# Forward pass of a 256-token hybrid layer stack with streamed weights

A Trainium2 kernel in Tile, and a series of changes to it. Each change is traced through the code, then its result is given.

The kernel carries 256 tokens of width 1024, as two 128-row tiles, through retention, MLP, recurrent, latent-attention, gated feed-forward and mixed-attention segments. Weights arrive in the fixed order of `STREAM`: `pump` loads them ahead into six `raw` buffers, and ScalarE and VectorE split most blocks into a high and a low float32r part in seven `hl` buffers. TensorE multiplies these parts into PSUM banks from `pp` (four slots) and `accp` (one slot for each tag), and VectorE sums the partial products out of the banks. Short follow-up steps are queued through `then` and traced when `get` or `front` calls `flush`, while `boundary` interleaves the end of one segment with the normalisation, the transposes and the start of the next. Tile derives waits from the tile accesses and gives out pool slots at first writes.

## The inputs

The reference program's inputs, by name, type and shape:

~~~text
x: float32 [1, 256, 1024]
positions: int32 [1, 256]
ret_w_in: float32 [2, 1024, 6144]
ret_gn_g: float32 [2, 2048]
ret_w_o: float32 [2, 2048, 1024]
lru_w_in: float32 [1, 1024, 2560]
lru_conv_w: float32 [1, 4, 1280]
lru_conv_b: float32 [1, 1280]
lru_w_a: float32 [1, 10, 128, 128]
lru_b_a: float32 [1, 1280]
lru_w_x: float32 [1, 10, 128, 128]
lru_b_x: float32 [1, 1280]
lru_lam: float32 [1, 1280]
lru_w_o: float32 [1, 1280, 1024]
mla_w_in: float32 [1, 1024, 704]
mla_q_norm: float32 [1, 384]
mla_kv_norm: float32 [1, 256]
mla_w_uq: float32 [1, 384, 1536]
mla_w_ukv: float32 [1, 256, 2048]
mla_w_o: float32 [1, 1024, 1024]
ln_g: float32 [4, 2, 1024]
ln_b: float32 [4, 2, 1024]
mlp_w1: float32 [4, 1024, 4096]
mlp_w2: float32 [4, 4096, 1024]
ffn1_norm_2: float32 [1, 1024]
ffn1_w1_2: float32 [1, 1024, 2816]
ffn1_w3_2: float32 [1, 1024, 2816]
ffn1_w2_2: float32 [1, 2816, 1024]
mix_norm_2: float32 [1, 1024]
w_in_2: float32 [1, 1024, 8192]
b_gate_2: float32 [1, 2048]
q_norm_2: float32 [1, 128]
k_norm_2: float32 [1, 128]
rel_bias_2: float32 [32, 24]
w_branch_a_2: float32 [1, 512, 1024]
w_branch_b_2: float32 [1, 1024, 1024]
w_out_2: float32 [1, 1024, 1024]
ffn2_norm_2: float32 [1, 1024]
ffn2_w1_2: float32 [1, 1024, 2816]
ffn2_w3_2: float32 [1, 1024, 2816]
ffn2_w2_2: float32 [1, 2816, 1024]
final_norm_2: float32 [1024]
~~~

## The kernel

This version passes the check below. Parts that the changes do not touch are left out, as marked.

~~~python
from contextlib import ExitStack
import numpy as np
import concourse.bass as bass
import concourse.tile as tile
from concourse import mybir
from concourse._compat import with_exitstack
F32 = mybir.dt.float32
F32R = mybir.dt.float32r
I32 = mybir.dt.int32
AF = mybir.ActivationFunctionType
ALU = mybir.AluOpType
AX = mybir.AxisListType
PSUM = bass.MemoryType.PSUM
DRAM = bass.MemoryType.DRAM
P = 128
S = 256
D = 1024
KD = D // P
ALPHA = 8.0 ** 0.25
LN_EPS = 1e-5
RMS_EPS = 1e-6
DFF = 4096
DFF2 = 2816
NEG = -1e30
PI = float(np.nextafter(np.float32(np.pi), np.float32(0)))
MAGIC = 12582912.0
DMA_AHEAD = 8
SPLIT_AHEAD = 5
RAW_BUFS = 6
HL_BUFS = 7
CMAX = 1024
FRONT = 6
TAIL = {("mlp", 0): 4, ("mlp", 1): 4, ("mlp", 2): 4, ("mlp", 3): 6, ("ffn", 1): 4, ("ffn", 2): 4}
MLP_LAG = 8
FFN_LAG = 5
MIX_B = (0, 2, 1)
LRU_STEPS = ("R0 G0 R1 G1 V0 V1 g1 R2 g0 V2 C0 S0 D0 C1 F0 R3 V3 C2 S1 D1 W0 F1 S2 R4 "
             "V4 C3 D2 G2 S3 D3 g2 F2 G4 C4 S4 D4 g4 W1 G3 g3 F3 F4 W2 W3 W4").split()
MLA_STEPS = ("k0 X0 v0 r0 r1 q0 p0 p1 q1 S0 S1 S2 N0 N1 k1 q2 N2 T0 r2 T1 V0 S3 T2 p2 N3 V1 v1 S4 N4 "
             "V2 q3 r3 T3 S5 T4 p3 N5 V3 o0 V4 T5 S6 N6 o1 V5 T6 S7 N7 V6 o2 T7 o3 V7").split()
MIX_STEPS = (
# ... lines 42 to 51 left out
def _stream():
    out = []
    def add(seg, name, layer, r0, kk, runs):
        out.append((seg, name, layer, r0, kk, tuple(runs)))
    def mlp(i):
        seg = f"mlp{i}"
        nf = DFF // P
        for j in range(nf + MLP_LAG):
            if j < nf:
                add(seg, "mlp_w1", i, 0, KD, [(j * P, P)])
            if j >= MLP_LAG:
                add(seg, "mlp_w2", i, (j - MLP_LAG) * P, 1, [(0, D)])
    def ret(j):
        seg = f"ret{j}"
        def proj(h):
            for part in "vgqk" if h == 0 else "vqkg":
                if part in "vg":
                    for c in range(4):
                        add(seg, "ret_w_in", j, c * 256, 2, [(2048 * (1 + "vg".index(part)) + h * 512, 512)])
                else:
                    for c in range(2):
                        add(seg, "ret_w_in", j, 0, KD, [("qk".index(part) * 1024 + h * 256 + c * P, P)])
        def wo(h):
            for c in range(4):
                add(seg, "ret_w_o", j, (4 * h + c) * P, 1, [(0, D)])
        proj(0)
        for h in range(1, 4):
            proj(h)
            wo(h - 1)
        wo(3)
    def lru():
        for step, j in LRU_STEPS:
            j = int(j)
            for c in range(2):
# ... lines 86 to 89 left out
                elif step == "W":
                    add("lru", "lru_w_o", 0, (2 * j + c) * P, 1, [(0, D)])
    def mla():
        for w, blocks in (((384, 320), (3, 3, 2)), ((0, 384), (2, 2, 2, 2))):
            for c, kk in enumerate(blocks):
# ... lines 95 to 110 left out
        for k in range(4, KD):
            add("mla", "mla_w_o", 0, k * P, 1, [(0, D)])
    def ffn(n):
        seg = f"ffn{n}"
        nf = DFF2 // P
        lag = FFN_LAG
        for j in range(nf + lag):
            if j < nf:
                add(seg, f"ffn{n}_w1_2", 0, 0, KD, [(j * P, P)])
                add(seg, f"ffn{n}_w3_2", 0, 0, KD, [(j * P, P)])
            if j >= lag:
                add(seg, f"ffn{n}_w2_2", 0, (j - lag) * P, 1, [(0, D)])
    def mix():
        o1 = 4608
        bproj = [(n, c) for n in MIX_B for c in range(4)]
        for n, c in bproj:
            add("mix", "w_in_2", 0, c * 256, 2, [(o1 + n * 512, 512)])
        for u, *k in MIX_STEPS:
            if u not in "qkvgAB" or k[0] in "ab":
                continue
            k = [int(c) for c in k]
            if u in "qk":
                p, g = k
                add("mix", "w_in_2", 0, 0, KD, [("qk".index(u) * 1536 + g * 512 + p * P, P)])
            elif u == "v":
                p, c = k
                add("mix", "w_in_2", 0, c * 256, 2,
                    [(3072 + g * 512 + p * P, P) for g in range(3)])
            elif u == "g":
                f, b = k
                add("mix", "w_in_2", 0, 0, KD, [(6144 + b * 1024 + f * P, P)])
            else:
                n = "ab"[u == "B"]
                add("mix", f"w_branch_{n}_2", 0, 0, 4 if u == "A" else 8, [(k[0] * P, P)])
        for k in range(KD):
            add("mix", "w_out_2", 0, k * P, 1, [(0, D)])
# ... lines 147 to 158 left out
STREAM = _stream()
SEGS = []
# ... lines 161 to 163 left out
LRU_WHOLE = (0, 1, 2)
WHOLE = {n for n, e in enumerate(STREAM) if e[1] == "lru_w_o" and e[3] // (2 * P) in LRU_WHOLE}
def _width(e):
    return e[4] * sum(w for _, w in e[5])
VEC = {}
# ... lines 169 to 174 left out
NVEC = _c
# ... lines 176 to 183 left out
def _consts():
# ... lines 185 to 199 left out
    c["invm"] = np.tile(inv, 4)[:, None]
    c["turn"] = np.eye(P)[np.arange(P) ^ 32]
    c["sgn"] = np.tile(np.repeat([-1.0, 1.0], 32), 2)[:, None]
# ... lines 203 to 207 left out
    sg = np.tile([-1.0, 1.0], 64)
# ... lines 209 to 225 left out
COFF, CARR, CHOT = _consts()
@with_exitstack
def kernel_body(ctx, tc, d, out, dbg=None):
# ... lines 229 to 231 left out
    const = ctx.enter_context(tc.tile_pool(name="const", bufs=1))
    rawp = ctx.enter_context(tc.tile_pool(name="rawp", bufs=RAW_BUFS))
    hlp = ctx.enter_context(tc.tile_pool(name="hlp", bufs=HL_BUFS))
    xp = ctx.enter_context(tc.tile_pool(name="xp", bufs=2))
    xtp = ctx.enter_context(tc.tile_pool(name="xtp", bufs=1))
    gbp = ctx.enter_context(tc.tile_pool(name="gbp", bufs=1))
    sm = ctx.enter_context(tc.tile_pool(name="sm", bufs=4))
    accp = ctx.enter_context(tc.tile_pool(name="accp", bufs=1, space=PSUM))
    pp = ctx.enter_context(tc.tile_pool(name="pp", bufs=4, space=PSUM))
    drp = ctx.enter_context(tc.tile_pool(name="drp", bufs=1, space=DRAM))
    def stt(o, a, s, b, op0, op1):
        nv.scalar_tensor_tensor(out=o, in0=a, scalar=s, in1=b, op0=op0, op1=op1)
    def tt(o, a, b, op, eng=None):
        (eng or nv).tensor_tensor(out=o, in0=a, in1=b, op=op)
    def ts2(o, a, s1, s2, op0, op1):
        nv.tensor_scalar(out=o, in0=a, scalar1=s1, scalar2=s2, op0=op0, op1=op1)
    def ts1(o, a, s1, op0):
        nv.tensor_scalar(out=o, in0=a, scalar1=s1, scalar2=None, op0=op0)
    def act(o, i, f, **kw):
        ns.activation(out=o, in_=i, func=f, **kw)
    def mm(o, a, b, start, stop):
        nt.matmul(out=o, lhsT=a, rhs=b, start=start, stop=stop)
    MUL, ADD, SUB, MAX = ALU.mult, ALU.add, ALU.subtract, ALU.max
    def psb(name="pp"):
        return pp.tile([P, 512], F32, tag="pp", name=name)
    def split(src, h, l):
        ns.copy(out=h, in_=src)
        tt(l, src, h.bitcast(F32), SUB)
    seg_off = {}
# ... lines 261 to 264 left out
    st = {"i": 0, "dma": 0, "split": 0, "base": 0, "pin": False, "raw": {}, "hl": {},
          "late": None, "soon": 0, "whole": [], "ahead": SPLIT_AHEAD, "then": []}
    NS = len(STREAM)
    def pump(i):
        n_dma, n_split = min(i + DMA_AHEAD, NS), min(i + st["ahead"], NS)
        n_split = min(n_split, st["base"] + HL_BUFS)
        while True:
            k = st["dma"]
            held = [st["split"]] + st["whole"] + [n for n, _ in st["late"] or ()]
            if k < n_dma and k - min(held) < RAW_BUFS:
                c = _width(STREAM[k])
                t = rawp.tile([P, CMAX], F32, tag="raw", name="raw")
                src = d["w_" + STREAM[k][0]][offs[k]:offs[k] + P * c]
                nc.sync.dma_start(out=t[:, :c], in_=src.rearrange("(p c) -> p c", p=P))
                st["raw"][k] = t
                st["dma"] += 1
                continue
            k = st["split"]
            if k >= n_split:
                break
            if k not in st["raw"]:
                if k >= i:
                    break
                low_next(1)
                continue
            c = _width(STREAM[k])
            t = st["raw"].pop(k)
            if k in WHOLE:
                st["hl"][k] = t[:, :c]
                st["whole"].append(k)
                st["split"] += 1
                continue
            hl = hlp.tile([P, 2, CMAX], F32R, tag="hl", name="hl")
            ns.copy(out=hl[:, 0, :c], in_=t[:, :c])
            low = (hl[:, 1, :c], t[:, :c], hl[:, 0, :c].bitcast(F32), SUB)
            if st["late"] is None or k < st["soon"]:
                tt(*low)
            else:
                st["late"].append((k, low))
            st["hl"][k] = hl
            st["split"] += 1
    def then(f, *a):
        st["then"].append((f, a))
    def flush():
# ... lines 309 to 328 left out
    def get(name):
        i = st["i"]
        e = STREAM[i]
        assert e[1] == name, (i, e, name)
        if not st["pin"]:
            st["base"] = i
        pump(i + 1)
        flush()
        st["i"] += 1
        hl = st["hl"].pop(i)
        if i in WHOLE:
            return hl
        c, kk = _width(e), e[4]
        return [hl[:, n, :c].rearrange("p (k w) -> p k w", k=kk) for n in range(2)]
    def ws(ps, ch, xT, kk, c0=0, first=True, last=True):
        h, l = ch
        for k in range(kk):
# ... lines 346 to 349 left out
    def ws2(bank, ch, xT, kk, c0=0):
        h, l = ch
        w = slice(c0, c0 + P)
        for k in range(kk):
            mm(bank, h[:, k, w], xT[:, k], k == 0, False)
            mm(bank[:, :S], l[:, k, w], xT[:, k, 0, :], False, k == kk - 1)
    def ws2_sum(bank, o):
        nv.tensor_reduce(out=o, in_=bank.rearrange("p (a n) -> p n a", a=2), axis=AX.X, op=ADD)
    def xs(ps, ch, xT, t, k0, kk, first, last, w0=0, w=None):
        h, l = ch
        w1 = h.shape[2] if w is None else w0 + w
        tok = slice(t * P, (t + 1) * P)
        for k in range(kk):
            mm(ps, xT[:, k0 + k, 0, tok], h[:, k, w0:w1], first and k == 0, False)
            mm(ps, xT[:, k0 + k, 0, tok], l[:, k, w0:w1], False, False)
            mm(ps, xT[:, k0 + k, 1, tok], h[:, k, w0:w1], False, last and k == kk - 1)
# ... lines 366 to 390 left out
    def acc_new():
        return [[accp.tile([P, 512], F32, tag=f"a{t}{n}", name=f"a{t}{n}") for n in range(2)]
                for t in range(2)]
    def down(acc, t, hid, ch, first, last, perm=False):
        h, l = ch
        tok = slice(t, S, 2) if perm else slice(t * P, (t + 1) * P)
# ... lines 397 to 402 left out
    def down_tail(acc, get_item, n_items, perm=False):
        pin(True)
        low_parts(True, n_items)
        items = [get_item(j) for j in range(n_items)]
        for t in range(2):
            tok = slice(t, S, 2) if perm else slice(t * P, (t + 1) * P)
            for n in range(2):
                w = slice(n * 512, (n + 1) * 512)
                for j, (hid, (h, l)) in enumerate(items):
                    if t == 1 and n == 1 and j >= n_items - 2:
                        if j == n_items - 2:
                            st["base"] += j
                            pump(st["i"])
                        yield acc[t]
                    a, b = hid[:, 0, tok], hid[:, 1, tok]
                    mm(acc[t][n], a, h[:, 0, w], False, False)
                    mm(acc[t][n], a, l[:, 0, w], False, False)
                    mm(acc[t][n], b, h[:, 0, w], False, j == n_items - 1)
            yield acc[t]
        pin(False)
    def front(names, xT, banks, done, stops=(2, 4)):
        pin(True)
        low_parts(True)
        out = [(get(name), banks()) for name in names]
        for g in range(2):
            for n, (ch, ps) in enumerate(out):
                for k in range(4 * g, 4 * g + 4):
                    mm(ps[:, 0:S], ch[0][:, k], xT[:, k, :, 0:P], k == 0, False)
                if g == 1 and n in stops:
                    yield
        low_next(2)
        for ch, ps in out:
            for k in range(4):
                mm(ps[:, S:2 * S], ch[0][:, k], xT[:, k, :, P:S], False, False)
        for n, (ch, ps) in enumerate(out):
            for k in range(4, 8):
                mm(ps[:, S:2 * S], ch[0][:, k], xT[:, k, :, P:S], False, False)
            v = ps.rearrange("p (t a n) -> p t a n", t=2, a=2)
            for k in range(KD):
                mm(v[:, :, 0], ch[1][:, k], xT[:, k, 0, :].rearrange("p (t n) -> p t n", t=2),
                   False, k == KD - 1)
            if n == len(out) - 3:
                low_parts(False)
            else:
                low_next(1)
            flush()
            done(n, ps)
            st["base"] += 1
            pump(st["i"])
        pin(False)
    def front_sum(ps, o):
        nv.tensor_reduce(out=o.rearrange("p (t n) -> p t n", t=2),
                         in_=ps.rearrange("p (t a n) -> p t n a", t=2, a=2), axis=AX.X, op=ADD)
    def front_banks():
        n = [0]
        def bank():
            n[0] += 1
            if n[0] > 2:
                return psb("fr")
            tag = f"a0{n[0] - 1}"
            return accp.tile([P, 512], F32, tag=tag, name=tag)
        return bank
    def new_x(t):
        return xp.tile([P, D], F32, tag=f"x{t}", name=f"x{t}")
    cs = {}
    def consts(pool, part, eng=nc.gpsimd):
        cs[part] = pool.tile([P, CARR[part].shape[1]], F32, name=f"cs{part}")
        eng.dma_start(out=cs[part], in_=d[f"consts{part}"])
    def C(k, a=0, n=None):
        part, o, w = COFF[k]
        return cs[part][:, o + a:o + (w if n is None else a + n)]
    x = [new_x(t) for t in range(2)]
    consts(const, 0, nc.sync)
    for t in range(2):
        for w in (slice(0, 512), slice(512, 1024)):
            nc.sync.dma_start(out=x[t][:, w], in_=d["x"][t * P:(t + 1) * P, w])
    vec = const.tile([P, NVEC], F32, name="vec")
    nc.gpsimd.dma_start(out=vec, in_=d["vec"])
    def V(k, a=0, n=1):
        return vec[:, VEC[k][0] + a:VEC[k][0] + a + n]
    ident = C("ident")
    mhalf = const.tile([P, 16], F32, name="mhalf")
    nv.memset(mhalf, -0.5)
    def rsqrt(o, v, mul, add):
        n = v.shape[-1]
        e = sm.tile([P, 16], F32, tag="ve", name="ve")
        ts2(e[:, :n], v, mul, add, MUL, ADD)
        tt(o, e[:, :n], mhalf[:, :n], ALU.pow, ng)
    def to_xT(xT, y, t, halves=(0, 1)):
        for g in halves:
            if t == 0:
                ps = psb("trp")
            else:
                ps = accp.tile([P, 512], F32, tag=f"a1{g}", name=f"a1{g}")
            ps = ps.rearrange("p (k n) -> p k n", k=4)
            for k in range(4):
                nt.transpose(ps[:, k], y[:, (4 * g + k) * P:(4 * g + k + 1) * P], ident)
            tok = slice(t * P, (t + 1) * P)
            split(ps, xT[:, 4 * g:4 * g + 4, 0, tok], xT[:, 4 * g:4 * g + 4, 1, tok])
    def new_xT():
        return xtp.tile([P, KD, 2, S], F32R, tag="xT", name="xT")
    def rows(name, idx, pool, tag):
        g = pool.tile([P, D], F32, tag=tag, name=tag)
        nc.gpsimd.dma_start(out=g, in_=d[name][idx].partition_broadcast(P))
        return g
    halves = [slice(0, 512), slice(512, 1024)]
    def post_ln(x, acc_t, t, g, b):
        z = new_x(t)
        bs = sm.tile([P, 2, 6], F32, tag="bs", name="bs")
        for n, w in enumerate(halves):
            stt(z[:, w], x[:, w], ALPHA, acc_t[n], MUL, ADD)
            nv.bn_stats(out=bs[:, n], in_=z[:, w])
            if n == 0:
                yield
        mv = sm.tile([P, 2], F32, tag="mv", name="mv")
        nv.bn_aggr(out=mv, in_=bs)
        rs = sm.tile([P, 1], F32, tag="rs", name="rs")
        rsqrt(rs, mv[:, 1:2], 1.0, LN_EPS)
        for w in halves:
            stt(z[:, w], z[:, w], mv[:, 0:1], g[:, w], SUB, MUL)
            stt(z[:, w], z[:, w], rs, b[:, w], MUL, ADD)
        return z
    def residual(x, acc_t, t, c):
        z = new_x(t)
        for n, w in enumerate(halves):
            stt(z[:, w], acc_t[n], c, x[:, w], MUL, ADD)
            if n == 0:
                yield
        return z
    def rms_rows(x, g, t):
        o = new_x(t)
        ss = sm.tile([P, 2], F32, tag="ss", name="ss")
        for n, w in enumerate(halves):
            act(o[:, w], x[:, w], AF.Square, accum_out=ss[:, n:n + 1])
        tt(ss[:, 0:1], ss[:, 0:1], ss[:, 1:2], ADD)
        rs = sm.tile([P, 1], F32, tag="rs", name="rs")
        rsqrt(rs, ss[:, 0:1], 1.0 / D, RMS_EPS)
        for w in halves:
            stt(o[:, w], x[:, w], rs, g[:, w], MUL, MUL)
        return o
    tabs = ctx.enter_context(ExitStack())
    tabp = tabs.enter_context(tc.tile_pool(name="tabp", bufs=1, side="right"))
    trig = {}
    sins = tabp.tile([P, S], F32, name="sins")
    sp2 = tabp.tile([P, 10], F32, name="sp2")
    spn = tabp.tile([P, 10], F32, name="spn")
    hb = tabp.tile([P, 2, 10], F32, name="hb")
# ... lines 550 to 553 left out
    trg = trges.enter_context(tc.tile_pool(name="trg", bufs=1, side="right"))
    pi_ = trg.tile([P, S], I32, name="pi_")
    pf = trg.tile([P, S], F32, name="pf")
    hot = trg.tile([33, 1024], F32, name="hot")
    rb = trg.tile([33, 24], F32, name="rb")
    def positions():
        nc.gpsimd.dma_start(out=pi_, in_=d["positions"].partition_broadcast(P))
        nv.memset(rb[32:33], 1.0)
        nc.gpsimd.dma_start(out=hot, in_=d["hot"])
        nc.gpsimd.dma_start(out=rb[0:32], in_=d["rel_bias_2"])
    def angles(k):
        if k == "r":
            nv.tensor_copy(out=pf, in_=pi_)
        ang = trg.tile([P, S], F32, name="ang")
        ts1(ang, pf, C("inv" + k), MUL)
        both = []
        for f, sh in (("sin", 0.0), ("cos", 0.25)):
            n_ = trg.tile([P, S], F32, tag="n" + f, name="n" + f)
            r_ = trg.tile([P, S], F32, tag="r" + f, name="r" + f)
            trig[f + k] = tabp.tile([P, S], F32, name=f + k)
            both.append((n_, r_, sh, trig[f + k]))
        for step in range(9):
            yield
            for n_, r_, sh, o in both:
                if step == 0:
                    ts2(n_, ang, float(1 / (2 * np.pi)), sh, MUL, ADD)
                elif step == 1:
                    ts1(n_, n_, MAGIC, ADD)
                elif step == 2:
                    ts1(n_, n_, -MAGIC, ADD)
                elif step < 6:
                    stt(r_, n_, -(C1, C2, C3)[step - 3], ang if step == 3 else r_, MUL, ADD)
                elif step == 6:
                    ts2(r_, r_, float(np.pi / 2) * (sh > 0), PI, ADD, ALU.min)
                elif step == 7:
                    ts1(r_, r_, -PI, MAX)
                else:
                    act(o, r_, AF.Sin)
        if k == "m":
            ts1(sins, trig["sinm"], C("sgn"), MUL)
    def gate_tables():
        ab = trg.tile([P, 10], F32, name="ab")
        ex = trg.tile([P, 10], F32, name="ex")
        s_ = trg.tile([P, 10], F32, name="s_")
        q_ = trg.tile([P, 10], F32, name="q_")
        po = trg.tile([P, 10], F32, name="po")
# ... lines 600 to 606 left out
        tt(q_, s_, s_, MUL)
        nv.memset(po, 1.0 / 17)
        for n in (15, 13, 11, 9, 7, 5, 3, 1):
            tt(po, po, q_, MUL)
            ts1(po, po, 1.0 / n, ADD)
        tt(po, po, s_, MUL)
        ts2(ab, lam, -1.0, 0.0, MUL, MAX)
        ts1(po, po, 4.0, MUL)
        stt(sp2, ab, 2.0, po, MUL, ADD)
        ts1(spn, sp2, -2.0, MUL)
        ts1(hb[:, 0], V("lru_b_a", 0, 10), 0.5, MUL)
        ts1(hb[:, 1], V("lru_b_x", 0, 10), 0.5, MUL)
    positions()
    xT0 = new_xT()
    to_xT(xT0, x[0], 0)
    def tables():
        yield from angles("m")
        yield
        gate_tables()
        yield from bias_vectors()
        trges.close()
    early_steps = tables()
    def early(j):
        if j >= 10:
            next(early_steps, None)
    def mlp(i, xT, perm=False, hook=None):
        nf = DFF // P
        tail = TAIL["mlp", i]
        with tc.tile_pool(name="mlpp", bufs=5) as mp:
            hid = {}
            def evac(j, r):
                h = mp.tile([P, 2, 2, S], F32R, tag="h", name="h")
                act(r, r, AF.Relu)
                act(r, r, AF.Square)
                ns.copy(out=h[:, :, 0], in_=r)
                then(tt, h[:, :, 1], r, h[:, :, 0].bitcast(F32), SUB)
                hid[j - 1], hid[j] = h[:, 0], h[:, 1]
            sums = {}
            def done(j, ps):
                if j % 2 == 0:
                    sums[0] = mp.tile([P, 2, S], F32, tag="su", name="su", bufs=3)
                front_sum(ps, sums[0][:, j % 2])
                if j % 2 == 1:
                    then(evac, j, sums[0])
            yield from front(["mlp_w1"] * FRONT, xT, front_banks(), done)
            acc = acc_new()
            for j in range(FRONT, nf + MLP_LAG):
                if hook:
                    hook(j)
                if j < nf:
                    ch = get("mlp_w1")
                    ps = psb()
                    ws2(ps, ch, xT, KD)
                    if j % 2 == 0:
                        su = mp.tile([P, 2, S], F32, tag="su", name="su", bufs=3)
                    ws2_sum(ps, su[:, j % 2])
                    if j % 2 == 1:
                        then(evac, j, su)
                c = j - MLP_LAG
                if 0 <= c < nf - tail:
                    ch = get("mlp_w2")
                    for t in range(2):
                        down(acc, t, hid[c], ch, c == 0, False, perm)
            yield from down_tail(acc, lambda j: (hid[nf - tail + j], get("mlp_w2")), tail, perm)
    def ret(j, xT):
        with tc.tile_pool(name="retp", bufs=2) as rp:
            hd = {}
            def rope(h, a, nm):
                cos, sin = trig["cosr"], trig["sinr"]
                b = rp.tile([P, S], F32, tag="rb", name="rb", bufs=1)
                o = rp.tile([P, 2, S], F32, tag=nm, name=nm)
                tt(o, a, cos[:, None, :].to_broadcast([P, 2, S]), MUL)
                for c, op in ((0, SUB), (1, ADD)):
                    tt(b, a[:, 1 - c], sin, MUL)
                    tt(o[:, c], o[:, c], b, op)
                hd[h, nm] = o
            def qk(h, nm, mid=None):
                a = rp.tile([P, 512], F32, tag="ra", name="ra")
                a = a.rearrange("p (c n) -> p c n", c=2)
                for c in range(2):
                    ps = psb()
                    ws2(ps, get("ret_w_in"), xT, KD)
                    ws2_sum(ps, a[:, c])
                    if c == 0 and mid:
                        mid()
                then(rope, h, a, nm)
            def vg(h, nm, mid=None, ps=None, c0=0):
                ps = ps or [psb() for _ in range(2)]
                for c in range(c0, 4):
                    ch = get("ret_w_in")
                    for t in range(2):
                        xs(ps[t], ch, xT, t, 2 * c, 2, c == 0, c == 3)
                    if c == 1 and mid:
                        mid()
                vg_out(h, nm, ps)
            def vg_out(h, nm, ps):
                if nm == "v":
                    o = rp.tile([P, 2, 2, 512], F32R, tag=nm, name=nm)
                else:
                    o = rp.tile([P, 2, 512], F32, tag=nm, name=nm, bufs=1)
                for t in range(2):
                    if nm == "v":
                        split(ps[t], o[:, t, 0], o[:, t, 1])
                    else:
                        act(o[:, t], ps[t], AF.Tanh, scale=0.5)
                        stt(o[:, t], o[:, t], 1.0, ps[t], ADD, MUL)
                hd[h, nm] = o
            def st_a(h):
# ... lines 715 to 720 left out
                s_ = rp.tile([P, 512], F32, tag="ra", name="s_")[:, :384]
                tt(s_, ps[:, :384], C("dec", h * 384, 384), MUL)
                s_t = rp.tile([P, 2, 384], F32R, tag="s_t", name="s_t", bufs=1)
                split(s_, s_t[:, 0], s_t[:, 1])
                hd[h, "s"] = s_t
            def st_b(h):
                s_t, v = hd.pop((h, "s")), hd.pop((h, "v"))
                parts = []
                for t in range(2):
# ... lines 730 to 734 left out
                    bs = sm.tile([P, 6], F32, tag="bs6", name="bs6")
                    mv = sm.tile([P, 2], F32, tag="mv", name="mv")
                    rs = sm.tile([P, 1], F32, tag="rs", name="rs")
                    nm = sm.tile([P, 1], F32, tag="nm", name="nm")
# ... lines 739 to 743 left out
            def st_n(h, parts):
                y = rp.tile([P, 2, 512], F32, tag="y", name="y", bufs=1)
# ... lines 746 to 753 left out
            def st_c(h):
                y = hd.pop((h, "y"))
                yT = rp.tile([P, 4, 2, S], F32R, tag="yT", name="yT")
# ... lines 757 to 784 left out
            else:
                ps = {nm: [psb() for _ in range(2)] for nm in "vg"}
                yield from xs_front([("ret_w_in", 2 * (n % 4), 2,
                                      [[(b, 0, 512)] for b in ps["vg"[n // 4]]], n == 3)
                                     for n in range(7)], xT)
# ... lines 790 to 793 left out
            for h in range(1, 4):
                vg(h, "v", lambda: st_a(h - 1))
                st_b(h - 1)
                qk(h, "q", lambda: st_y(h - 1))
                qk(h, "k", lambda: st_c(h - 1))
                vg(h, "g", (lambda: st_a(3)) if h == 3 else None)
                if h == 3:
                    st_b(3)
                wo(h - 1, {0: st_y, 2: st_c} if h == 3 else {})
            yT = hd.pop((3, "yT"))
            yield from down_tail(acc, lambda c: (yT[:, c], get("ret_w_o")), 4)
    def lru(xT):
        with tc.tile_pool(name="lrup", bufs=2) as lp:
            rec, gate, uvs, yTs, half, parts, xcs = {}, {}, {}, {}, {}, {}, {}
            def conv(j, xc):
                wab = lp.tile([P, 2, 2, P], F32, tag="wab", name="wab")
                nc.gpsimd.dma_start(out=wab, in_=d["lru_wab"][j])
                uc = lp.tile([P, 2, S], F32, tag="uc", name="uc", bufs=3)
                for w in range(3, -1, -1):
# ... lines 813 to 820 left out
            def gelu_a(j, g):
                g2 = lp.tile([P, 2, S], F32, tag="g2", name="g2", bufs=3)
# ... lines 823 to 830 left out
            def step_c(j):
                wab, uc = uvs.pop(j)
                th = lp.tile([P, 2, 2, S], F32, tag="th", name="th")
# ... lines 834 to 840 left out
                u = lp.tile([P, 2, S], F32, tag="u", name="u")
                e = lp.tile([P, 2, S], F32, tag="e", name="e")
# ... lines 843 to 848 left out
            def step_s(j):
                s_ = lp.tile([P, 2, S], F32, tag="s_", name="s_")
                act(s_, parts[j][2], AF.Sqrt)
                parts[j].append(s_)
            def step_d(j):
                uc, th, u, e, s_ = parts.pop(j)
                b_ = lp.tile([P, 2, S], F32, tag="b_", name="b_", bufs=1)
# ... lines 856 to 861 left out
                hh = lp.tile([P, 2, S], F32, tag="hh", name="hh", bufs=3)
# ... lines 863 to 866 left out
            def finish(j):
# ... lines 868 to 872 left out
                yT = lp.tile([P, 2, 2, S], F32R, tag="yT", name="yT", bufs=3)
                split(hh, yT[:, :, 0], yT[:, :, 1])
                yTs[j] = yT
            gs = lp.tile([P, 2, S], F32, tag="gs", name="gs", bufs=1)
            def done(n, ps):
                j, c = n // 2, n % 2
                if c == 0 and j != 1:
                    xcs[j // 2] = lp.tile([P, 2, S], F32, tag="xc", name="xc")
                front_sum(ps, gs[:, c] if j == 1 else xcs[j // 2][:, c])
                if c == j == 1:
                    gelu_a(0, gs)
# ... lines 884 to 913 left out
    def mla(xT):
        scale = 192.0 ** -0.5
        with tc.tile_pool(name="mlap", bufs=2) as ap:
            pk, pq = ([psb() for _ in range(2)] for _ in range(2))
            fes = ExitStack()
            fp = fes.enter_context(tc.tile_pool(name="mlaf", bufs=2, side="right"))
            gr = fp.tile([P, 5, P], F32, tag="gr", name="gr", bufs=1)
# ... lines 921 to 923 left out
            cns = [fp.tile([P, 7, P], F32, tag="cn", name="cn") for _ in range(2)]
            ssk, ssq = (sm.tile([P, 2], F32, tag="ss2", name="ss2") for _ in range(2))
            def square(t, ps, a, b, ss):
                act(cns[t][:, a:b], ps[t][:, :(b - a) * P], AF.Square, accum_out=ss[:, t:t + 1])
            def latents(ps, a, b, ss, g):
                w = (b - a) * P
                rs = sm.tile([P, 2], F32, tag="rs2", name="rs2")
# ... lines 931 to 942 left out
            cT = ap.tile([P, 5, 2, S], F32R, tag="cT", name="cT", bufs=1)
            kr = ap.tile([P, S], F32, tag="kr", name="kr", bufs=1)
            kb = ap.tile([P, S], F32, tag="qb", name="kb", bufs=1)
# ... lines 946 to 994 left out
            for t in range(2):
                latT(t, accp.tile([P, 512], F32, tag=f"a0{t}", name=f"a0{t}"), (4, 5, 3, 6), 3, 2)
# ... lines 997 to 1002 left out
            oT = ap.tile([P, 8, 2, S], F32R, tag="oT", name="oT", bufs=1)
            qz = []
            hd = {}
            def unit(u, n):
                if u == "k":
                    kn = ap.tile([P, 4, S], F32, tag="kn", name="kn")
# ... lines 1009 to 1016 left out
                elif u == "v":
                    v = ap.tile([P, 2, 512], F32, tag="v", name="v")
# ... lines 1019 to 1025 left out
                elif u == "q":
# ... lines 1027 to 1030 left out
                    qn = ap.tile([P, 2, S], F32, tag="qn", name="qn")
# ... lines 1032 to 1034 left out
                elif u == "r":
# ... lines 1036 to 1038 left out
                    qr = ap.tile([P, S], F32, tag="qr", name="qr")
                    ns.copy(out=qr, in_=ps[:, :S])
                    hd["r", n] = ps, qr
                else:
                    ps, qr = hd.pop(("r", n))
                    qb = ap.tile([P, S], F32, tag="qb", name="qb", bufs=1)
# ... lines 1045 to 1052 left out
            def st_s(h):
# ... lines 1054 to 1059 left out
                s_ = ap.tile([P, 384], F32, tag="s_", name="s_", bufs=3)
                tt(s_, ps[:, :384], C("cmask"), ADD)
                mx = sm.tile([P, 2], F32, tag="mx", name="mx")
# ... lines 1063 to 1065 left out
                sums = sm.tile([P, 2], F32, tag="sums", name="sums")
# ... lines 1067 to 1076 left out
            def st_t(h):
# ... lines 1078 to 1081 left out
                pT = ap.tile([P, 384], F32, tag="pT", name="pT")
# ... lines 1083 to 1092 left out
            for u, n in MLA_STEPS:
                n = int(n)
                if u == "X":
# ... lines 1096 to 1098 left out
                    fp = fes.enter_context(tc.tile_pool(name="mlaz", bufs=1, side="right"))
                    for c in range(4):
                        qz.append(fp.tile([P, S], F32, name=f"qz{c}"))
                        nv.memset(qz[c][64 * (1 - c % 2):64 * (2 - c % 2)], 0.0)
                elif u in "SNTV":
                    {"S": st_s, "N": st_n, "T": st_t, "V": st_v}[u](n)
                elif u == "o":
                    if not acc:
                        acc = acc_new()
# ... lines 1108 to 1110 left out
                else:
                    unit(u, n)
            yield from down_tail(acc, lambda c: (oT[:, 4 + c], get("mla_w_o")), 4)
            fes.close()
    def ffn(seg, xT):
        nf = DFF2 // P
        lag = FFN_LAG
        w = [f"ffn{seg}_w{k}_2" for k in (1, 3, 2)]
        tail = TAIL["ffn", seg]
        with tc.tile_pool(name="ffnp", bufs=8) as mp:
            hid = {}
            def evac(j, a, b):
                r = mp.tile([P, S], F32, tag="r", name="r", bufs=2)
                act(r, a, AF.Tanh, scale=0.5)
                then(evac_on, j, r, a, b)
            def evac_on(j, r, a, b):
                h = mp.tile([P, 2, S], F32R, tag="h", name="h")
                stt(r, r, 1.0, a, ADD, MUL)
                tt(r, r, b, MUL)
                ns.copy(out=h[:, 0], in_=r)
                then(tt, h[:, 1], r, h[:, 0].bitcast(F32), SUB)
                hid[j] = h
            sums = {}
            def done(n, ps):
                if n % 2 == 0:
                    sums[0] = mp.tile([P, 2, S], F32, tag="su", name="su", bufs=3)
                front_sum(ps, sums[0][:, n % 2])
                if n % 2 == 1:
                    then(evac, n // 2, sums[0][:, 0], sums[0][:, 1])
            yield from front([w[k % 2] for k in range(FRONT)], xT, front_banks(), done,
                             (4, 5) if seg == 1 else (3, 4))
            acc = acc_new()
            for j in range(FRONT // 2, nf + lag):
                if j < nf:
                    su = mp.tile([P, 2, S], F32, tag="su", name="su", bufs=3)
                    for n in range(2):
                        ps = psb()
                        ws2(ps, get(w[n]), xT, KD)
                        ws2_sum(ps, su[:, n])
                    then(evac, j, su[:, 0], su[:, 1])
                c = j - lag
                if c < 0:
                    continue
                if c < nf - tail:
                    ch = get(w[2])
                    for t in range(2):
                        down(acc, t, hid[c], ch, c == 0, False)
            yield from down_tail(acc, lambda j: (hid[nf - tail + j], get(w[2])), tail)
    bd = drp.tile([4, 8, 256], F32, name="bd")
    def bias_vectors():
        with tc.tile_pool(name="bvp", bufs=1, side="right") as bp:
            bv = bp.tile([8, 1024], F32, name="bv")
# ... lines 1163 to 1168 left out
    def mix(xT, bd):
        with ExitStack() as es:
            mp = es.enter_context(tc.tile_pool(name="mixp", bufs=1))
            oTB = mp.tile([P, 8, 2, S], F32R, name="oTB")
            oTA = mp.tile([P, 4, 2, S], F32R, name="oTA")
            wes = es.enter_context(ExitStack())
            wp = wes.enter_context(tc.tile_pool(name="mixw", bufs=2))
            bes = es.enter_context(ExitStack())
            bp = bes.enter_context(tc.tile_pool(name="mixb", bufs=1, side="right"))
            hd = {}
            rt = bp.tile([P, 2, 2, 2, P], F32, name="rt")
            gq = wp.tile([P, 4, P], F32, tag="bq", name="gq", bufs=4)
            cs[2] = wp.tile([P, 512], F32, tag="pe", name="ax", bufs=4)
# ... lines 1182 to 1192 left out
            qT = bp.tile([P, 8, S], F32, name="qTB")
            kT = bp.tile([P, 2, S], F32, name="kTB")
            vB = bp.tile([P, 2, S], F32, name="vB")
            def nrope_in(pss, w):
                parts = []
                for ps in pss:
                    q = wp.tile([P, 512], F32, tag="bq", name="bq", bufs=4)
                    r = wp.tile([P, 512], F32, tag="pe", name="br", bufs=4)
# ... lines 1201 to 1204 left out
            def nrope(parts, nh, n):
                w = nh * P
                rss = []
                for q, r in parts:
                    ss = sm.tile([P, 4], F32, tag="ss4", name="ss4")
                    rs = sm.tile([P, 4], F32, tag="rs4", name="rs4")
# ... lines 1211 to 1241 left out
            def side_bank():
                tag = ("a00", "a01", "a10")[nb[0] % 3]
                nb[0] += 1
                return accp.tile([P, 512], F32, tag=tag, name=tag)
            def b_s(h):
# ... lines 1247 to 1250 left out
                mx = sm.tile([P, 2], F32, tag="mx", name="mx")
# ... lines 1252 to 1254 left out
                e = wp.tile([P, 512], F32, tag="pe", name="pe", bufs=4)
                su = sm.tile([P, 2], F32, tag="sums", name="sums")
# ... lines 1257 to 1267 left out
            def b_t(h):
# ... lines 1269 to 1274 left out
                pT = wp.tile([P, 512], F32, tag="pT", name="pT")
# ... lines 1276 to 1285 left out
            def bias_rows(p):
                tb = wp.tile([P, 2, 5, P], F32, tag="tb", name="tb")
# ... lines 1288 to 1292 left out
                return (tb, wp.tile([P, 2, 3, S], F32, tag="aqk", name="aqk"),
                        wp.tile([P, 2, 384], F32, tag="av", name="av"))
# ... lines 1295 to 1316 left out
            def a_s(p, t):
# ... lines 1318 to 1326 left out
                for hh in range(2):
                    e = wp.tile([P, 512], F32, tag="pe", name="pe", bufs=4)
                    tab = tb[:, hh].rearrange("p a n -> p (a n)")[:, (1 - t) * P:(5 - t) * P]
                    tt(e, pss[hh], tab, ADD)
                    mx = sm.tile([P, 1], F32, tag="mx1", name="mx1")
                    nv.tensor_reduce(out=mx, in_=e, axis=AX.X, op=MAX, negate=True)
                    su = sm.tile([P, 1], F32, tag="sums1", name="sums1")
# ... lines 1334 to 1340 left out
            def a_t(*k):
                out = []
                for e, su in hd.pop(("e", "a") + k):
# ... lines 1344 to 1346 left out
                    pT = wp.tile([P, 512], F32, tag="pT", name="pT")
# ... lines 1348 to 1351 left out
            def a_v(p, t):
                pTs = hd.pop(("p", "a", p, t))
                v = hd["a", p][2]
                if t == 0:
                    hd["ao", p] = accp.tile([P, 512], F32, tag="a11", name="ao")
# ... lines 1357 to 1372 left out
            for u, *k in MIX_STEPS:
# ... lines 1374 to 1396 left out
                elif u == "g":
                    if th is None:
                        bes.close()
                        bp = bes.enter_context(tc.tile_pool(name="mixg", bufs=1, side="right"))
                        th = bp.tile([P, 16, S], F32, name="thg")
                        hbg = bp.tile([P, 16], F32, name="hbg")
# ... lines 1403 to 1410 left out
                else:
# ... lines 1412 to 1420 left out
                    if m is None:
                        wes.close()
                        wp = wes.enter_context(tc.tile_pool(name="mixm", bufs=2))
                        m = wp.tile([P, 8, 2, S], F32R, tag="m", name="m", bufs=1)
                    pm = ps.pop(("m", n))
                    a = wp.tile([P, S], F32, tag="ma", name="ma")
                    b = wp.tile([P, S], F32, tag="mb", name="mb")
# ... lines 1428 to 1437 left out
    def tap(name):
        if dbg and name in dbg:
            for t in range(2):
                nc.sync.dma_start(out=dbg[name][t * P:(t + 1) * P, :], in_=x[t])
    def boundary(prev, fin, nxt):
        def rest(f):
            while True:
                try:
                    next(f)
                except StopIteration as e:
                    return e.value
        f = fin(0, next(prev))
        next(f)
        low_next(1)
        y0 = rest(f)
        xT = new_xT()
        f = fin(1, next(prev))
        next(f)
        to_xT(xT, y0, 0, (0,))
        next(prev)
        to_xT(xT, y0, 0, (1,))
        next(prev)
        next(prev, None)
        g = nxt(xT)
        next(g)
        y1 = rest(f)
        to_xT(xT, y1, 1, (0,))
        next(g)
        to_xT(xT, y1, 1, (1,))
        return g
    def ln(i, n):
        g, b = rows("ln_g", (i, n), gbp, "gB"), rows("ln_b", (i, n), tabp, "bB")
        def fin(t, a):
            x[t] = yield from post_ln(x[t], a, t, g, b)
            return x[t]
        return fin
    def ln_rms(i, n, name):
        last = ln(i, n)
        g = rows(name, (0,), tabp, "gC")
        def fin(t, a):
            return rms_rows((yield from last(t, a)), g, t)
        return fin
    def rms(name, c):
        g = rows(name, (0,), gbp, "gB")
        def fin(t, a):
            x[t] = yield from residual(x[t], a, t, c)
            return rms_rows(x[t], g, t)
        return fin
    order = [lambda xT: ret(0, xT), lambda xT: mlp(0, xT, hook=early), lru, lambda xT: mlp(1, xT), mla,
             lambda xT: mlp(2, xT), lambda xT: ret(1, xT), lambda xT: mlp(3, xT, True)]
    st["ahead"] = 1
    pump(0)
    st["ahead"] = SPLIT_AHEAD
    consts(tabp, 1, nc.sync)
    to_xT(xT0, x[1], 1)
    pump(0)
    for _ in angles("r"):
        pass
    g = order[0](xT0)
    for i in range(7):
        g = boundary(g, ln(i // 2, i % 2), order[i + 1])
        tap("mf"[i % 2] + str(i // 2))
    xd = drp.tile([S, D], F32, name="xd")
    for t in range(2):
        nc.gpsimd.dma_start(out=xd[t * P:(t + 1) * P, :], in_=x[t])
    for t in range(2):
        x[t] = new_x(t)
        nc.gpsimd.dma_start(out=x[t], in_=xd[t:S:2, :])
    g = boundary(g, ln_rms(3, 1, "ffn1_norm_2"), lambda xT: ffn(1, xT))
    tap("f3")
    tabs.close()
    g = boundary(g, rms("mix_norm_2", 0.25), lambda xT: mix(xT, bd))
    tap("ffn1")
    g = boundary(g, rms("ffn2_norm_2", 0.5), lambda xT: ffn(2, xT))
    tap("mix")
    gf = rows("final_norm_2", (), gbp, "gB")
    for t in range(2):
        a = next(g)
        y = new_x(t)
        ss = sm.tile([P, 2], F32, tag="ss", name="ss")
        for n, w in enumerate(halves):
            stt(x[t][:, w], a[n], 0.25, x[t][:, w], MUL, ADD)
            act(a[n], x[t][:, w], AF.Square, accum_out=ss[:, n:n + 1])
            tt(y[:, w], x[t][:, w], gf[:, w], MUL)
            if t == 1 and n == 0:
                next(g)
                next(g)
        tt(ss[:, 0:1], ss[:, 0:1], ss[:, 1:2], ADD)
        rs = sm.tile([P, 1], F32, tag="rs", name="rs")
# ... lines 1527 to 1563 left out
def kernel(**inputs):
# ... lines 1565 to 1568 left out
    for name, a in pack(inputs).items():
        a = np.ascontiguousarray(a)
        arrays[f"in_{name}_dram"] = a
        d[name] = nc.dram_tensor(f"in_{name}_dram", a.shape, mybir.dt.from_np(a.dtype),
                                 kind="ExternalInput").ap()
    out = nc.dram_tensor("out_0_dram", (S, D), F32, kind="ExternalOutput").ap()
# ... lines 1575 to 1579 left out
~~~

## The check

Each version is built for the chip and then run in the instruction-level simulator with its race detector on. The run must end, and the outputs must be finite and agree with the reference within bounds. A version can fail by a data race (a PSUM bank conflict among them), a semaphore race, a deadlock, NaN or inf, wrong values, a read of memory that it has not written, or a refusal by the build. The simulator fills memory that was never written with NaN and refuses most reads of bytes that still belong to an earlier tile. Tile gives a tile its slot at its first write; tiles of one tag take their slots in the order in which the code first writes them, while other ready work may be reordered; a deadlock over slots is found when the kernel is built.

## Change 1, to the kernel above

This one passes the check and is taken as given; some later changes start from it.

~~~diff
--- before.py
+++ after.py
@@ -529,6 +529,20 @@
             if n == 0:
                 yield
         return z
+    def gain_rows(x, g, t, rms):
+        o = new_x(t)
+        for w in halves:
+            tt(o[:, w], x[:, w], g[:, w], MUL)
+        rms[t] = sm.tile([P, 1], F32, tag="rs", name="rms")
+        def factor():
+            sq = accp.tile([P, 512], F32, tag="a11", name="sq")
+            ss = sm.tile([P, 2], F32, tag="ss", name="ss")
+            for n, w in enumerate(halves):
+                act(sq, x[:, w], AF.Square, accum_out=ss[:, n:n + 1])
+            tt(ss[:, 0:1], ss[:, 0:1], ss[:, 1:2], ADD)
+            rsqrt(rms[t], ss[:, 0:1], 1.0 / D, RMS_EPS)
+        rms[t, "f"] = factor
+        return o
     def rms_rows(x, g, t):
         o = new_x(t)
         ss = sm.tile([P, 2], F32, tag="ss", name="ss")
~~~

## Change 2, on top of change 1

~~~diff
--- before.py
+++ after.py
@@ -1126,14 +1126,26 @@
                     unit(u, n)
             yield from down_tail(acc, lambda c: (oT[:, 4 + c], get("mla_w_o")), 4)
             fes.close()
-    def ffn(seg, xT):
+    def ffn(seg, xT, rms):
         nf = DFF2 // P
         lag = FFN_LAG
         w = [f"ffn{seg}_w{k}_2" for k in (1, 3, 2)]
         tail = TAIL["ffn", seg]
         with tc.tile_pool(name="ffnp", bufs=8) as mp:
             hid = {}
-            def evac(j, a, b):
+            fac = mp.tile([P, S], F32, name="fac", bufs=1)
+            def factors():
+                one = mp.tile([P, P], F32, name="one", bufs=1)
+                nv.memset(one, 1.0)
+                ps = psb()
+                for t in range(2):
+                    dg = mp.tile([P, P], F32, name=f"dg{t}", bufs=1)
+                    ts1(dg, ident, rms[t], MUL)
+                    mm(ps[:, t * P:(t + 1) * P], one, dg, True, True)
+                ns.copy(out=fac, in_=ps[:, :S])
+            def evac(j, su):
+                tt(su, su, fac[:, None, :].to_broadcast([P, 2, S]), MUL)
+                a, b = su[:, 0], su[:, 1]
                 r = mp.tile([P, S], F32, tag="r", name="r", bufs=2)
                 act(r, a, AF.Tanh, scale=0.5)
                 then(evac_on, j, r, a, b)
@@ -1147,10 +1159,17 @@
             sums = {}
             def done(n, ps):
                 if n % 2 == 0:
-                    sums[0] = mp.tile([P, 2, S], F32, tag="su", name="su", bufs=3)
-                front_sum(ps, sums[0][:, n % 2])
-                if n % 2 == 1:
-                    then(evac, n // 2, sums[0][:, 0], sums[0][:, 1])
+                    sums[n // 2] = mp.tile([P, 2, S], F32, tag="su", name="su", bufs=3)
+                front_sum(ps, sums[n // 2][:, n % 2])
+                if n == 0:
+                    for t in range(2):
+                        rms[t, "f"]()
+                elif n == 4:
+                    factors()
+                    for j in range(2):
+                        then(evac, j, sums[j])
+                elif n == 5:
+                    then(evac, 2, sums[2])
             yield from front([w[k % 2] for k in range(FRONT)], xT, front_banks(), done,
                              (4, 5) if seg == 1 else (3, 4))
             acc = acc_new()
@@ -1161,7 +1180,7 @@
                         ps = psb()
                         ws2(ps, get(w[n]), xT, KD)
                         ws2_sum(ps, su[:, n])
-                    then(evac, j, su[:, 0], su[:, 1])
+                    then(evac, j, su)
                 c = j - lag
                 if c < 0:
                     continue
@@ -1485,17 +1504,17 @@
             x[t] = yield from post_ln(x[t], a, t, g, b)
             return x[t]
         return fin
-    def ln_rms(i, n, name):
+    def ln_gain(i, n, name, rms):
         last = ln(i, n)
         g = rows(name, (0,), tabp, "gC")
         def fin(t, a):
-            return rms_rows((yield from last(t, a)), g, t)
+            return gain_rows((yield from last(t, a)), g, t, rms)
         return fin
-    def rms(name, c):
+    def rms(name, c, later=None):
         g = rows(name, (0,), gbp, "gB")
         def fin(t, a):
             x[t] = yield from residual(x[t], a, t, c)
-            return rms_rows(x[t], g, t)
+            return rms_rows(x[t], g, t) if later is None else gain_rows(x[t], g, t, later)
         return fin
     order = [lambda xT: ret(0, xT), lambda xT: mlp(0, xT, hook=early), lru, lambda xT: mlp(1, xT), mla,
              lambda xT: mlp(2, xT), lambda xT: ret(1, xT), lambda xT: mlp(3, xT, True)]
@@ -1517,12 +1536,14 @@
     for t in range(2):
         x[t] = new_x(t)
         nc.gpsimd.dma_start(out=x[t], in_=xd[t:S:2, :])
-    g = boundary(g, ln_rms(3, 1, "ffn1_norm_2"), lambda xT: ffn(1, xT))
+    later = {}
+    g = boundary(g, ln_gain(3, 1, "ffn1_norm_2", later), lambda xT: ffn(1, xT, later))
     tap("f3")
     tabs.close()
     g = boundary(g, rms("mix_norm_2", 0.25), lambda xT: mix(xT, bd))
     tap("ffn1")
-    g = boundary(g, rms("ffn2_norm_2", 0.5), lambda xT: ffn(2, xT))
+    later2 = {}
+    g = boundary(g, rms("ffn2_norm_2", 0.5, later2), lambda xT: ffn(2, xT, later2))
     tap("mix")
     gf = rows("final_norm_2", (), gbp, "gB")
     for t in range(2):
~~~

The change feeds both ffn segments rows with only the gain applied, and multiplies the projection sums in evac by the row scale that factors spreads into fac. Two things are to be checked: whether the two r buffers suffice for the order in which evac, evac_on and the deferred tt are traced, and whether factors finds a free pp bank while front holds its banks.

`done(4)` queues `evac` for pairs 0 and 1, and the `flush()` ahead of `done(5)` runs both, so two `r` tiles fill both slots. Each queues its `evac_on`, and `done(5)` adds `evac` 2 behind these. The main loop's first `get` then traces both `evac_on` calls, which queue their `then(tt, h[:, 1], r, h[:, 0].bitcast(F32), SUB)`, and `evac` 2, whose `act(r, a, AF.Tanh, scale=0.5)` needs a third slot. Only the deferred `tt` calls, traced in the second `get`, free one.

In that `get`, `pump(i + 1)` precedes `flush()` and traces `ns.copy(out=hl[:, 0, :c], in_=t[:, :c])` and `tt(*low)`. The Trainium skill, page "PSUM — Partial Sum Buffer", calls the ScalarE and VectorE queues strict FIFO. The copy stands behind the waiting `act`, `tt(*low)` needs the copy, and the deferred `tt` stands behind `tt(*low)`. The `act` waits for that `tt`, so the circle closes with 2 of 2 slots held.

`factors` runs after `front_sum` has read banks 2 and 3, so its `ps` finds a `pp` slot.

Verdict: it deadlocks.

Result: the version deadlocked.

~~~text
DeadlockException: Deadlock detected!
Tile raw_11908 (needed by I-11909, InstDMACopy from kernel.py::278) is waiting for a slot of tag 'raw' (without tag= or offset=, a tile's tag is its name) of pool 'rawp' (bufs=6); all of that tag's slots are held by raw_11733, raw_11735, raw_11789, raw_11823, raw_11853, raw_11880.
Tile r_11803 (needed by I-11804, InstActivation from kernel.py::251) is waiting for a slot of tag 'r' (without tag= or offset=, a tile's tag is its name) of pool 'ffnp' (bufs=2); all of that tag's slots are held by r_11777, r_11780.
Tile pp_11934 (needed by I-11944, InstMatmult from kernel.py::253) is waiting for a slot of tag 'pp' (without tag= or offset=, a tile's tag is its name) of pool 'pp' (bufs=4); all of that tag's slots are held by pp_11822, pp_11852, pp_11879, pp_11907.
[cut]
~~~

## Change 3, to the kernel above

This one passes the check and is taken as given; a later change starts from it.

~~~diff
--- before.py
+++ after.py
@@ -668,7 +668,7 @@
                     for t in range(2):
                         down(acc, t, hid[c], ch, c == 0, False, perm)
             yield from down_tail(acc, lambda j: (hid[nf - tail + j], get("mlp_w2")), tail, perm)
-    def ret(j, xT):
+    def ret(j, xT, hook=None):
         with tc.tile_pool(name="retp", bufs=2) as rp:
             hd = {}
             def rope(h, a, nm):
@@ -695,7 +695,12 @@
                 for c in range(c0, 4):
                     ch = get("ret_w_in")
                     for t in range(2):
-                        xs(ps[t], ch, xT, t, 2 * c, 2, c == 0, c == 3)
+                        if hook and h == c == t == 0:
+                            hook(nm, ps, ch)
+                        else:
+                            xs(ps[t], ch, xT, t, 2 * c, 2, c == 0, c == 3)
+                    if hook and h == 0:
+                        hook(nm, c)
                     if c == 1 and mid:
                         mid()
                 vg_out(h, nm, ps)
~~~

## Change 4, on top of change 3

~~~diff
--- before.py
+++ after.py
@@ -265,8 +265,8 @@
     st = {"i": 0, "dma": 0, "split": 0, "base": 0, "pin": False, "raw": {}, "hl": {},
           "late": None, "soon": 0, "whole": [], "ahead": SPLIT_AHEAD, "then": []}
     NS = len(STREAM)
-    def pump(i):
-        n_dma, n_split = min(i + DMA_AHEAD, NS), min(i + st["ahead"], NS)
+    def pump(i, n_dma=DMA_AHEAD):
+        n_dma, n_split = min(i + n_dma, NS), min(i + st["ahead"], NS)
         n_split = min(n_split, st["base"] + HL_BUFS)
         while True:
             k = st["dma"]
@@ -471,13 +471,20 @@
     def C(k, a=0, n=None):
         part, o, w = COFF[k]
         return cs[part][:, o + a:o + (w if n is None else a + n)]
+    idle = gbp.tile([P, D], F32, tag="gB", name="gB")[:, :S]
+    nv.memset(idle, 0.0)
     x = [new_x(t) for t in range(2)]
-    consts(const, 0, nc.sync)
-    for t in range(2):
-        for w in (slice(0, 512), slice(512, 1024)):
-            nc.sync.dma_start(out=x[t][:, w], in_=d["x"][t * P:(t + 1) * P, w])
+    consts(const, 0, nc.scalar)
+    for w in (slice(0, 512), slice(512, 1024)):
+        nc.sync.dma_start(out=x[0][:, w], in_=d["x"][0:P, w])
+    st["ahead"] = 0
+    pump(0, 1)
+    nc.scalar.dma_start(out=x[1], in_=d["x"][P:2 * P])
     vec = const.tile([P, NVEC], F32, name="vec")
-    nc.gpsimd.dma_start(out=vec, in_=d["vec"])
+    def idle_mm(n):
+        ps = accp.tile([P, 512], F32, tag="a11", name="a11")
+        for _ in range(n):
+            mm(ps[:, :S], idle[:, :P], idle, True, True)
     def V(k, a=0, n=1):
         return vec[:, VEC[k][0] + a:VEC[k][0] + a + n]
     ident = C("ident")
@@ -556,11 +563,13 @@
     pf = trg.tile([P, S], F32, name="pf")
     hot = trg.tile([33, 1024], F32, name="hot")
     rb = trg.tile([33, 24], F32, name="rb")
-    def positions():
-        nc.gpsimd.dma_start(out=pi_, in_=d["positions"].partition_broadcast(P))
+    def late_inputs():
+        nc.sync.dma_start(out=pi_, in_=d["positions"].partition_broadcast(P))
+        nc.sync.dma_start(out=vec, in_=d["vec"])
+        consts(tabp, 1, nc.sync)
+        nc.sync.dma_start(out=hot, in_=d["hot"])
         nv.memset(rb[32:33], 1.0)
-        nc.gpsimd.dma_start(out=hot, in_=d["hot"])
-        nc.gpsimd.dma_start(out=rb[0:32], in_=d["rel_bias_2"])
+        nc.sync.dma_start(out=rb[0:32], in_=d["rel_bias_2"])
     def angles(k):
         if k == "r":
             nv.tensor_copy(out=pf, in_=pi_)
@@ -616,9 +625,10 @@
         ts1(spn, sp2, -2.0, MUL)
         ts1(hb[:, 0], V("lru_b_a", 0, 10), 0.5, MUL)
         ts1(hb[:, 1], V("lru_b_x", 0, 10), 0.5, MUL)
-    positions()
+    idle_mm(4)
     xT0 = new_xT()
     to_xT(xT0, x[0], 0)
+    idle_mm(1)
     def tables():
         yield from angles("m")
         yield
@@ -802,6 +812,8 @@
                 qk(h, "q", lambda: st_y(h - 1))
                 qk(h, "k", lambda: st_c(h - 1))
                 vg(h, "g", (lambda: st_a(3)) if h == 3 else None)
+                if hook:
+                    hook("h", h)
                 if h == 3:
                     st_b(3)
                 wo(h - 1, {0: st_y, 2: st_c} if h == 3 else {})
@@ -1488,16 +1500,29 @@
             x[t] = yield from residual(x[t], a, t, c)
             return rms_rows(x[t], g, t)
         return fin
-    order = [lambda xT: ret(0, xT), lambda xT: mlp(0, xT, hook=early), lru, lambda xT: mlp(1, xT), mla,
+    ang = angles("r")
+    first_rows = []
+    def opening(nm, a, ch=None):
+        if ch and nm == "v":
+            for x_, w_ in ((0, 0), (1, 0), (0, 1)):
+                for k in range(2):
+                    mm(a[0], xT0[:, k, x_, 0:P], ch[w_][:, k], x_ == w_ == k == 0, False)
+            to_xT(xT0, x[1], 1)
+            st["ahead"] = SPLIT_AHEAD
+            pump(st["i"])
+        elif ch:
+            xs(a[0], ch, xT0, 0, 0, 2, True, False)
+        elif (nm, a) == ("v", 1):
+            late_inputs()
+        elif nm == "g":
+            for _ in range(3):
+                next(ang, None)
+        elif (nm, a) == ("h", 1):
+            first_rows.extend((rows("ln_g", (0, 0), gbp, "gB"), rows("ln_b", (0, 0), tabp, "bB")))
+    order = [lambda xT: ret(0, xT, opening), lambda xT: mlp(0, xT, hook=early), lru, lambda xT: mlp(1, xT), mla,
              lambda xT: mlp(2, xT), lambda xT: ret(1, xT), lambda xT: mlp(3, xT, True)]
     st["ahead"] = 1
     pump(0)
-    st["ahead"] = SPLIT_AHEAD
-    consts(tabp, 1, nc.sync)
-    to_xT(xT0, x[1], 1)
-    pump(0)
-    for _ in angles("r"):
-        pass
     g = order[0](xT0)
     for i in range(7):
         g = boundary(g, ln(i // 2, i % 2), order[i + 1])
~~~

The change reorders the opening: inputs move between queues, idle matmuls are added, and the second transpose, late_inputs and the angles steps run from a hook inside ret. Two things are to be checked: whether pi_, vec, cs[1] and the cosr and sinr tables are written before their first readers, and whether idle, first_rows and the rows of ln can take turns in the gB slot.

Head 0 is streamed in the order "vgqk". `hook("v", 1)` traces `late_inputs`, which writes `pi_`, `vec` and `cs[1]`. The g chunks then give four times three `next(ang, None)`, 12 steps against the ten that `angles("r")` needs. So `cosr` and `sinr` precede the `rope` of q and k, and `vec` is first read by `st_c` during head 1. This place holds.

The tag `gB` has one slot. `idle` leaves it after `idle_mm(1)`. `ret` is a generator, and `boundary(g, ln(i // 2, i % 2), order[i + 1])` evaluates `ln(0, 0)` before running it, so `ln` writes the second `gB` tile. Inside `ret`, `hook("h", 1)` loads a third through `rows`.

The second tile is read in `post_ln`, after `ret` yields. The third tile's DMA waits on its issuing sequencer, as the Trainium skill states (page "DMA: Bandwidth & Descriptors"), so GpSimd's later `ALU.pow` in `rsqrt` stays behind it. The second half's read of `g` follows, on VectorE, the first half's `stt` with `rs`, which needs that `pow`. Slot, reader, `pow` and DMA wait in a circle.

Verdict: it deadlocks.

Result: the version deadlocked.

~~~text
DeadlockException: Deadlock detected!
Tile gB_802 (needed by I-803, InstDMACopy from kernel.py::513) is waiting for a slot of tag 'gB' (without tag= or offset=, a tile's tag is its name) of pool 'gbp' (bufs=1); all of that tag's slots are held by gB_152.
Tile raw_1121 (needed by I-1122, InstDMACopy from kernel.py::278) is waiting for a slot of tag 'raw' (without tag= or offset=, a tile's tag is its name) of pool 'rawp' (bufs=6); all of that tag's slots are held by raw_1024, raw_1048, raw_1097, raw_924, raw_941, raw_994.
Tile pp_1047 (needed by I-1060, InstMatmult from kernel.py::253) is waiting for a slot of tag 'pp' (without tag= or offset=, a tile's tag is its name) of pool 'pp' (bufs=4); all of that tag's slots are held by pp_1023, pp_963, pp_976, pp_993.
[cut]
~~~

## Change 5, on top of change 1

~~~diff
--- before.py
+++ after.py
@@ -1126,15 +1126,27 @@
                     unit(u, n)
             yield from down_tail(acc, lambda c: (oT[:, 4 + c], get("mla_w_o")), 4)
             fes.close()
-    def ffn(seg, xT):
+    def ffn(seg, xT, rms):
         nf = DFF2 // P
         lag = FFN_LAG
         w = [f"ffn{seg}_w{k}_2" for k in (1, 3, 2)]
         tail = TAIL["ffn", seg]
         with tc.tile_pool(name="ffnp", bufs=8) as mp:
             hid = {}
-            def evac(j, a, b):
-                r = mp.tile([P, S], F32, tag="r", name="r", bufs=2)
+            fac = mp.tile([P, S], F32, name="fac", bufs=1)
+            def factors():
+                one = mp.tile([P, P], F32, name="one", bufs=1)
+                nv.memset(one, 1.0)
+                ps = psb()
+                for t in range(2):
+                    dg = mp.tile([P, P], F32, name=f"dg{t}", bufs=1)
+                    ts1(dg, ident, rms[t], MUL)
+                    mm(ps[:, t * P:(t + 1) * P], one, dg, True, True)
+                ns.copy(out=fac, in_=ps[:, :S])
+            def evac(j, su):
+                tt(su, su, fac[:, None, :].to_broadcast([P, 2, S]), MUL)
+                a, b = su[:, 0], su[:, 1]
+                r = mp.tile([P, S], F32, tag="r", name="r", bufs=4)
                 act(r, a, AF.Tanh, scale=0.5)
                 then(evac_on, j, r, a, b)
             def evac_on(j, r, a, b):
@@ -1147,10 +1159,17 @@
             sums = {}
             def done(n, ps):
                 if n % 2 == 0:
-                    sums[0] = mp.tile([P, 2, S], F32, tag="su", name="su", bufs=3)
-                front_sum(ps, sums[0][:, n % 2])
-                if n % 2 == 1:
-                    then(evac, n // 2, sums[0][:, 0], sums[0][:, 1])
+                    sums[n // 2] = mp.tile([P, 2, S], F32, tag="su", name="su", bufs=3)
+                front_sum(ps, sums[n // 2][:, n % 2])
+                if n == 0:
+                    for t in range(2):
+                        rms[t, "f"]()
+                elif n == 4:
+                    factors()
+                    for j in range(2):
+                        then(evac, j, sums[j])
+                elif n == 5:
+                    then(evac, 2, sums[2])
             yield from front([w[k % 2] for k in range(FRONT)], xT, front_banks(), done,
                              (4, 5) if seg == 1 else (3, 4))
             acc = acc_new()
@@ -1161,7 +1180,7 @@
                         ps = psb()
                         ws2(ps, get(w[n]), xT, KD)
                         ws2_sum(ps, su[:, n])
-                    then(evac, j, su[:, 0], su[:, 1])
+                    then(evac, j, su)
                 c = j - lag
                 if c < 0:
                     continue
@@ -1485,17 +1504,17 @@
             x[t] = yield from post_ln(x[t], a, t, g, b)
             return x[t]
         return fin
-    def ln_rms(i, n, name):
+    def ln_gain(i, n, name, rms):
         last = ln(i, n)
         g = rows(name, (0,), tabp, "gC")
         def fin(t, a):
-            return rms_rows((yield from last(t, a)), g, t)
+            return gain_rows((yield from last(t, a)), g, t, rms)
         return fin
-    def rms(name, c):
+    def rms(name, c, later=None):
         g = rows(name, (0,), gbp, "gB")
         def fin(t, a):
             x[t] = yield from residual(x[t], a, t, c)
-            return rms_rows(x[t], g, t)
+            return rms_rows(x[t], g, t) if later is None else gain_rows(x[t], g, t, later)
         return fin
     order = [lambda xT: ret(0, xT), lambda xT: mlp(0, xT, hook=early), lru, lambda xT: mlp(1, xT), mla,
              lambda xT: mlp(2, xT), lambda xT: ret(1, xT), lambda xT: mlp(3, xT, True)]
@@ -1517,12 +1536,14 @@
     for t in range(2):
         x[t] = new_x(t)
         nc.gpsimd.dma_start(out=x[t], in_=xd[t:S:2, :])
-    g = boundary(g, ln_rms(3, 1, "ffn1_norm_2"), lambda xT: ffn(1, xT))
+    later = {}
+    g = boundary(g, ln_gain(3, 1, "ffn1_norm_2", later), lambda xT: ffn(1, xT, later))
     tap("f3")
     tabs.close()
     g = boundary(g, rms("mix_norm_2", 0.25), lambda xT: mix(xT, bd))
     tap("ffn1")
-    g = boundary(g, rms("ffn2_norm_2", 0.5), lambda xT: ffn(2, xT))
+    later2 = {}
+    g = boundary(g, rms("ffn2_norm_2", 0.5, later2), lambda xT: ffn(2, xT, later2))
     tap("mix")
     gf = rows("final_norm_2", (), gbp, "gB")
     for t in range(2):
~~~

The change moves the row scale in both ffn segments from the input rows to the projection sums, through factors and fac, and gives r four buffers. Two things are to be checked: whether the r slots cover every evac traced before the deferred tt of an earlier pair, and whether the three su slots cover the sums held until fac is written and the main loop's next su.

`done(4)` queues `evac` 0 and 1, and `done(5)` queues `evac` 2. `evac` 2 is traced while the first two `r` tiles still await their deferred `tt`, so three are live; `bufs=4` holds these and the tile of `evac` 3. The fifth tile belongs to `evac` 4, queued at the end of the j = 4 trip, four `get` calls after `done(5)`. The `flush()` ahead of `done(5)` ran `evac` 0, so the first of those calls traces `evac_on` 0 and the second its `tt`. The fifth tile therefore follows a release.

`sums[0]`, `sums[1]` and `sums[2]` are first written in `done(0)`, `done(2)` and `done(4)`, filling three `su` slots. `fac` is written in `done(4)`, ahead of every `evac`, through a bank whose `pp` slot `front_sum` of banks 2 and 3 has freed. The next `su` is first written by `ws2_sum(ps, su[:, n])` at j = 3. The `get` before it has traced `evac_on` 0, whose `tt(r, r, b, MUL)` is the last read of `sums[0]`. For j = 4 and j = 5, `evac_on` 1 and 2 likewise come first, so each slot is freed by earlier lines.

Verdict: it passes the check.

Result: the version passed the check.

## Change 6, on top of change 5

~~~diff
--- before.py
+++ after.py
@@ -1139,6 +1139,7 @@
                 nv.memset(one, 1.0)
                 ps = psb()
                 for t in range(2):
+                    rms[t, "f"]()
                     dg = mp.tile([P, P], F32, name=f"dg{t}", bufs=1)
                     ts1(dg, ident, rms[t], MUL)
                     mm(ps[:, t * P:(t + 1) * P], one, dg, True, True)
@@ -1146,7 +1147,7 @@
             def evac(j, su):
                 tt(su, su, fac[:, None, :].to_broadcast([P, 2, S]), MUL)
                 a, b = su[:, 0], su[:, 1]
-                r = mp.tile([P, S], F32, tag="r", name="r", bufs=4)
+                r = mp.tile([P, S], F32, tag="r", name="r", bufs=2)
                 act(r, a, AF.Tanh, scale=0.5)
                 then(evac_on, j, r, a, b)
             def evac_on(j, r, a, b):
@@ -1159,17 +1160,12 @@
             sums = {}
             def done(n, ps):
                 if n % 2 == 0:
-                    sums[n // 2] = mp.tile([P, 2, S], F32, tag="su", name="su", bufs=3)
-                front_sum(ps, sums[n // 2][:, n % 2])
-                if n == 0:
-                    for t in range(2):
-                        rms[t, "f"]()
-                elif n == 4:
-                    factors()
-                    for j in range(2):
-                        then(evac, j, sums[j])
-                elif n == 5:
-                    then(evac, 2, sums[2])
+                    sums[0] = mp.tile([P, 2, S], F32, tag="su", name="su", bufs=3)
+                front_sum(ps, sums[0][:, n % 2])
+                if n % 2 == 1:
+                    if n == 1:
+                        factors()
+                    then(evac, n // 2, sums[0])
             yield from front([w[k % 2] for k in range(FRONT)], xT, front_banks(), done,
                              (4, 5) if seg == 1 else (3, 4))
             acc = acc_new()
~~~

The change calls the rms closures inside factors, runs factors when the first pair of front sums is done, queues each evac with its own pair, and returns r to two buffers. Two things are to be checked: whether the bank ps in factors can get a pp slot while front's later banks are open, and whether two r buffers suffice for the traced order of evac and evac_on.

`front_banks` gives the first two blocks `a00` and `a01` and the other four `psb("fr")`, and `pp` has `bufs=4`. The loop over `g` writes all six banks before any `done`, so at `done(1)` the `fr` tiles hold 4 of 4 slots. `front_sum` reads them only in `done(2)` to `done(5)`. `factors`, called in `done(1)`, traces `mm(ps[:, t * P:(t + 1) * P], one, dg, True, True)` as the first write of a fifth `pp` tile.

By the Trainium skill, page "PSUM — Partial Sum Buffer", matmuls start and complete in program order. This one stands ahead of bank 2's second-half matmuls for k = 4 to 7 and of its low-part matmuls. The fifth tile waits for a `front_sum`, that sum waits for those matmuls, and they wait behind the fifth tile's own matmul. The circle is closed.

`evac` 0 is queued in `done(1)` and `evac` 1 in `done(3)`. The flushes ahead of `done(2)` and `done(3)` trace `evac` 0 and `evac_on` 0, so the deferred `tt` is queued in front of `evac` 1. Two `r` buffers suffice; the `pp` slots alone stop the build.

Verdict: it deadlocks.

Result: the version deadlocked.

~~~text
DeadlockException: Deadlock detected!
Tile pp_11679 (needed by I-11690, InstMatmult from kernel.py::253) is waiting for a slot of tag 'pp' (without tag= or offset=, a tile's tag is its name) of pool 'pp' (bufs=4); all of that tag's slots are held by fr_11529, fr_11530, fr_11531, fr_11532.
Tile raw_11750 (needed by I-11751, InstDMACopy from kernel.py::278) is waiting for a slot of tag 'raw' (without tag= or offset=, a tile's tag is its name) of pool 'rawp' (bufs=6); all of that tag's slots are held by raw_11484, raw_11655, raw_11657, raw_11659, raw_11703, raw_11725.
If the tiles on a line above must be live at the same time, raise bufs= for their tag or give some of them another tag.
  line 1606, in kernel: with tile.TileContext(nc) as tc:
~~~
